# A change to a kernel

A Trainium2 kernel in raw Bass. Each change is traced through the code before it is run; then its result is given, and at the end why.

## The inputs

From the reference program:

~~~python
D_MODEL = 1024
BATCH = 1
SEQ = 512
DEPTH = 2
CHUNK = 64
HEAD_DIM = 64
ROT_DIM = HEAD_DIM // 4
ROPE_THETA = 500000.0
N_HEADS_A = 6
N_HEADS_B = 5
N_HEADS_C = 5
WIDTH_A = N_HEADS_A * HEAD_DIM
WIDTH_B = N_HEADS_B * HEAD_DIM
WIDTH_C = N_HEADS_C * HEAD_DIM
MIX_WIDTH = WIDTH_A + WIDTH_B + WIDTH_C
IDX_HEADS = 8
IDX_DIM = 64
TOPK_MAX = 256
PREV_CHUNKS = 8
BAND = (PREV_CHUNKS + 1) * CHUNK
REL_CLIP = 128
Q_BLOCK = 128
N_BRANCH = 3
FFN_HIDDEN = -(-8 * D_MODEL // (3 * 256)) * 256
RMS_EPS = 1e-6
FORGET_BIAS_LO = 2.0
FORGET_BIAS_HI = 6.0
SPLIT_SIZES = (WIDTH_A, WIDTH_A, WIDTH_A, IDX_HEADS * IDX_DIM, IDX_DIM, IDX_HEADS,
               3 * WIDTH_B, 3 * WIDTH_C, N_HEADS_C, N_BRANCH * D_MODEL)
IN_WIDTH = sum(SPLIT_SIZES)
CTX_LEN = 256
GRID_W = 64
POOL_WIDTH = 512
POOL_WINDOWS = (2, 4, 8, 16)
POOL_GROUPS = len(POOL_WINDOWS)
POOL_GC = POOL_WIDTH // POOL_GROUPS
N_HEADS = 4
V_DIM = 2 * HEAD_DIM
QK_WIDTH = N_HEADS * 2 * HEAD_DIM
ROPE_BASE = 10000.0
def setup_inputs(seed=0):
    out = dict(first_inputs(seed))
    for name, value in second_inputs(seed + 1).items():
        if name != "x":
            out[name + "_2"] = value
    return out
def setup_inputs(seed=0):
    import zlib
    import numpy as np
    out = dict(_drawn_inputs(seed))
    spreads = {}
    factors = {'ada_b': 3.679,
     'norm1_g': 4.099,
     'rel_bias': 3.373,
     'g_mix_2': 7.047,
     'g_mlp_2': 3.836,
     'lam_q2_2': 5.216,
     'g_subln_2': 8.0}
    for name, (base, spread) in spreads.items():
        noise = np.random.default_rng([zlib.crc32(name.encode()), seed]).standard_normal(out[name].shape)
        drawn = base * np.exp(spread * noise) if base else spread * noise
        out[name] = __import__('jax').numpy.asarray(drawn.astype(out[name].dtype))
    for name, factor in factors.items():
        out[name] = (out[name] * factor).astype(out[name].dtype)
    return out
~~~

## The kernel

This version passes the check below. Parts that the changes do not touch are left out, as marked.

~~~python
from contextlib import ExitStack
import numpy as np
import concourse.bass as bass
from concourse import mybir
from concourse.alu_op_type import AluOpType as ALU
F32 = mybir.dt.float32
F32R = mybir.dt.float32r
BF16 = mybir.dt.bfloat16
I32 = mybir.dt.int32
ACT = mybir.ActivationFunctionType
AX = mybir.AxisListType
P = 128
D = 1024
KT = D // P
T = 512
TT = T // P
TC = 256
TA = TC + T
HD = 64
# ... lines 20 to 24 left out
HA, HB, HC, HI = 6, 5, 5, 8
WA, WB, WC = HA * HD, HB * HD, HC * HD
OQA, OKA, OVA = 0, WA, 2 * WA
OQI = 3 * WA
# ... lines 29 to 38 left out
TQI, TKI, NT = 9, 13, 29
FCOL, WICOL = HD, 96
# ... lines 41 to 46 left out
DEPTH = 2
PAD = 8
UPAD = TA + 4 * PAD
REL_ROW = 512
SLOT = KT * 2 * P
# ... lines 52 to 60 stand in the diff
class Signal:
    def __init__(self, nc, scope, name, counts, step=1):
        self.sem, self.step, self.value = scope.enter_context(nc.semaphore(name)), step, 0
        self.counts = counts.setdefault(name, {})
    def up(self, *key):
        self.value += self.step
        self.counts[key] = self.value
        return self.sem, self.step
    def note(self, *key):
        self.counts[key] = self.value
    def at(self, *key):
        return self.sem, self.counts.get(key, self.step)
class Map:
    def __init__(self, nc, at):
        self.nc, self.at = nc, at
    def take(self, name, shape, dt=F32):
        size = int(np.prod(shape[1:])) * (2 if dt == BF16 else 4)
        t = self.nc.alloc_sbuf_tensor_at(name, shape, dt, offset=self.at)
        self.at += -(-size // 32) * 32
        return t
# ... lines 81 to 101 left out
ADA = ada_groups()
ADA_BANKS = {"start": (0, 2), "norm1": (3, 6), "norm2": (3, 6), "in1": (3, 6), "in2": (3, 6), "rope": (6, 7), "A": (6, 7), "B": (6, 7), "feed": (6, 7),
             "gm": (6, 7), "up2": (6, 7)}
ROUND = 8
TILES2 = {0: (("q", 1), ("k", 1), ("u", 3), ("u", 2)), 1: (("q", 2), ("k", 2), ("v", 1), ("p", 3)),
          2: (("p", 2), ("q", 3), ("k", 3), ("u", 1)), 3: (("u", 0), ("end", 0))}
FILL = {"index": [("A", "q", c) for c in range(3)],
# ... lines 109 to 118 stand in the diff
OUT2_AT = {3: 4, 4: 5, 7: 3, 8: 2, 9: 6, 11: 1, 13: 0}
CENTRE_IN = {("q", 2): 3, ("v", 1): 2, ("u", 0): 1}
# ... lines 121 to 126 left out
def out2_banks(n, last):
    return [(3, 4, 0, 1)[n % 4]] if last else [(3, 4, 5, 0, 1, 2)[(2 * n + s) % 6] for s in range(2)]
# ... lines 129 to 135 stand in the diff
        yield *item, FILL_BANKS[stage][n % len(FILL_BANKS[stage])]
# ... lines 137 to 148 stand in the diff
        for _ in range(done, (i + 1) * total // slots):
            next(steps)
        done = (i + 1) * total // slots
        if i == slots - 1:
            for _ in steps:
                pass
        yield
# ... lines 156 to 165 left out
    def matrix(key, w, c0, cols, kt=KT, r0=0):
# ... lines 167 to 252 left out
def program(nc, counts, a):
    tensor, vector, scalar, gpsimd, sync = nc.tensor, nc.vector, nc.scalar, nc.gpsimd, nc.sync
    scope = ExitStack()
    def signal(name, step=1):
        return Signal(nc, scope, name, counts, step)
    top = Map(nc, SBUF0)
    X = top.take("x", [P, KT, TA])
# ... lines 260 to 263 left out
    ident, perm, meanm, dup, dupperm, sel = (cst[:, n, :] for n in range(6))
    eps = top.take("eps", [P, 1])
    cond = top.take("cond", [P, KT, 32 + 3 * ROUND - 3])
    mod = top.take("mod", [P, 48, 3])
    ada_bias = top.take("ada_bias", [P, 2 * DEPTH, 48])
# ... lines 269 to 277 left out
    one = Map(nc, top.at)
    identb = one.take("identity_bf16", [P, P], BF16)
    causal = one.take("causal_bf16", [P, P], BF16)
    hh = one.take("h_hi", [P, KT, T], F32R)
    hl = one.take("h_lo", [P, KT, T], F32R)
    ropec = one.take("rope_cos", [P, T])
# ... lines 284 to 292 stand in the diff
    cond_in = tmp1.take("cond_in", [P, 3, KT])
    cond_sigmoid = tmp1.take("cond_sigmoid", [P, 3, KT])
    pos = tmp1.take("pos_int", [P, T], I32)
# ... lines 296 to 298 left out
    oh = mix.take("o_hi", [P, 8, T], F32R)
    ol = mix.take("o_lo", [P, 8, T], F32R)
    q_b = Map(nc, mix.at - 10 * 4 * T).take("q_b", [P, 2, T])
    k_b = Map(nc, mix.at - 2 * 4 * T).take("k_b", [P, 2, T])
    att = Map(nc, mix.at)
    maska = att.take("select_mask", [P, TT, T], BF16)
# ... lines 305 to 314 stand in the diff
    work_out = Map(nc, gat.at).take("squares_out", [P, 3, T])
# ... lines 316 to 346 left out
    psum = scope.enter_context(nc.psum_tensor("psum", [P, 8 * 512], F32))
    bank = [psum[:, 512 * n:512 * n + 512] for n in range(8)]
    bt = pcol[:, 2 * KT:2 * KT + NT]
    bg = pcol[:, 2 * KT + NT:]
    heads_c = slice(FCOL, FCOL + HC)
    F, z = (frow[heads_c, n, :] for n in range(2))
# ... lines 353 to 355 left out
    for n, (key, kt, cols, pieces) in enumerate(order):
        slab[key] = (n % RAW, n_split % 2, kt, cols)
# ... lines 358 to 364 stand in the diff
    tile = signal("tile_done")
    ada_row, ada_col = signal("ada_row_done"), signal("ada_columns_done")
# ... lines 367 to 377 stand in the diff
    rope_a, rope_b, gated = signal("rope_product_a"), signal("rope_product_b"), signal("gated")
    def part_of(work, n, x0, x1):
        at = 0 if work.shape[-1] == TA else TC
        return work[:, n, x0 - at:x1 - at]
    def queries(kind, t):
        return q_b[:, t, :] if kind == "B" and t < 2 else qk[:, t, :]
    def keys(kind, t):
        return k_b[:, t, :] if kind == "B" and t < 2 else qk[:, 3 + t, :]
    def values_of(kind, c):
        if kind == "B" and c < 2:
            return X[:, :, c * P:c * P + P].rearrange("p (n a) d -> p n a d", a=2)[:, :, 0, :]
        return val[:, :, c * P:c * P + P]
# ... lines 390 to 400 left out
        for n, (key, kt, cols, pieces) in enumerate(order):
# ... lines 402 to 414 left out
    def gpsimd_engine():
        used = [None, None]
        for n, (key, kt, cols, pieces) in enumerate(order):
# ... lines 418 to 424 left out
            for half, (c0, c1) in enumerate(((0, kt // 2 * cols), (kt // 2 * cols, size))):
                gpsimd.tensor_scalar(whi[:, r, c0:c1], raw[:, raw_slot, c0:c1], 1.0, 1.0, ALU.mult,
                                     ALU.mult).then_inc(*split_hi.up(*key, half))
                gpsimd.wait_ge(*split_hi.at(*key, half))
                gpsimd.tensor_tensor(wlo[:, r, c0:c1], raw[:, raw_slot, c0:c1], whi[:, r, c0:c1].bitcast(F32),
                                     ALU.subtract).then_inc(*split.up(*key, half))
            split.note(*key)
# ... lines 432 to 438 stand in the diff
            if not rounds:
                return
            def columns(r):
                layer, j = rounds[r][-1]
                tensor.wait_ge(*ada_moved.at(layer, j))
# ... lines 444 to 489 left out
        def linear(key, w, c, h, cuts, banks, rows=None, k0=0):
# ... lines 491 to 610 left out
        def turn_values(l, kind, c, bk):
            tensor.wait_ge(*moved.at(l, kind, "v", c))
            for j in range(TT):
# ... lines 614 to 634 stand in the diff
            def swap_query(n, bk):
# ... lines 636 to 683 left out
        def top(l):
            steps = ada_steps("rope", l)
            turns = iter(ROPE_ORDER)
            for n, (kind, which, c, bk) in enumerate(fill_banks("top")):
                for k, _ in enumerate(tile1(l, kind, which, c, bk)):
                    if (kind, which, c) in (("B", "v", 1), ("B", "q", 0)) and k in (0, 3, 6):
                        t = next(turns)
                        swap(qk[:, t, :], T, 4 + t // 3, (l, "A", t), perm, moved.at(l, "A", "qk"[t // 3], t % 3))
# ... lines 692 to 765 stand in the diff
            for jj in range(KT // 2):
                for br in range(3 if jj else 0):
                    w = split_slab((l, "gate", jj, br))
                    for q in range(2):
                        bk = q
                        linear((l, "gate", jj, br, q), w, q * P, (hh, hl), [(0, T)], [bk])
                        free[bk] = moved.at(l, "gate", jj, br, q)
# ... lines 773 to 781 stand in the diff
                        tensor.wait_ge(*free[bk])
# ... lines 783 to 861 left out
            def turn(u, j0):
                n, t, nk, _ = units[u]
                q, j1 = u % 2, min(j0 + 4, nk // P)
                if j0 >= j1:
                    return
                tensor.wait_ge(*normed.at(L, "2", u))
                tensor.wait_ge(*free[6])
                for j in range(j0, j1):
                    ins = tensor.transpose(bank[6][:, (j - j0) * P:(j - j0) * P + P], prob2[:, q, j * P:j * P + P], ident)
                ins.then_inc(*turned.up(L, "2", u, j0))
                turned.note(L, "2", u)
                free[6] = probt_out.at(L, "2", u, j0)
# ... lines 874 to 890 left out
                tensor.wait_ge(*squared.at(L, "head", n))
# ... lines 892 to 1071 left out
        tensor.wait_ge(*dve_misc.at("cond"))
        start = ada_steps("start")
        for _ in range(ROUND - 1):
# ... lines 1075 to 1085 left out
        units = []
# ... lines 1087 to 1091 left out
    def scalar_engine():
        def layer_columns(l):
            scalar.dma_start(pcol[:], a["cols1"][l]).then_inc(*loaded["cols"].up(l))
        scalar.dma_start(cst[:], a["consts"]).then_inc(*loaded["const"].up())
# ... lines 1096 to 1102 stand in the diff
        scalar.dma_start(ada_bias[:], a["ada_b_cols"].rearrange("l p n -> p l n")).then_inc(*loaded["ada_bias"].up())
        layer_columns(0)
        scalar.dma_start(X[:, :, TC:TA], a["x_t"].rearrange("(k p) t -> p k t", p=P)).then_inc(*loaded["x"].up())
        def ada_steps(name, l=None):
            bk, cols = ADA_BANKS[name]
            for r, slots in enumerate(ada_rounds(ADA[name if l is None else (name, l)])):
                for _ in slots:
                    yield
                scalar.wait_ge(*ada_row.at("ada", *slots[-1]))
                scalar.copy(ada_rows[:, r % 2, :], bank[bk][:, 0:256]).then_inc(*ada_moved.up(*slots[-1]))
                for slot in slots:
                    ada_moved.note(*slot)
            yield
# ... lines 1116 to 1180 left out
        def move_tile1(l, kind, which, c, bk):
# ... lines 1182 to 1189 left out
            elif which == "k":
                t0 = TILE_OF[kind, "k"] + c
                scalar.activation(keys(kind, c), bank[bk][:, :], ACT.Identity,
                                  bias=bt[:, t0:t0 + 1]).then_inc(*moved.up(*key))
            else:
# ... lines 1195 to 1201 left out
                scalar.activation(staged(kind, c), bank[bk][:, :], ACT.Identity,
                                  bias=bt[:, t0:t0 + 1]).then_inc(*moved.up(*key))
                late.append((kind, c, bk))
        def move_values1(l, kind, c, bk):
            src = bank[bk][:, :].rearrange("p (n c) -> p n c", n=TT)
            scalar.wait_ge(*turned.at(l, kind, "v", c))
            scalar.copy(values_of(kind, c), src).then_inc(*moved.up(l, kind, "vt", c))
        def forget_log(l):
            scalar.wait_ge(*dve_misc.at(l, "absf"))
            scalar.activation(F, F, ACT.Exp, scale=-1.0).then_inc(*act_misc.up(l, "expf"))
            scalar.wait_ge(*act_misc.at(l, "expf"))
# ... lines 1213 to 1223 stand in the diff
        def top(l):
            steps = ada_steps("rope", l)
            fill = fill1(l, "top")
            for n in range(len(FILL["top"])):
                for k in range(KT):
                    next(fill)
# ... lines 1230 to 1319 stand in the diff
                        g = gate_place(jj, 2 * br + q)
                        if jj == 0:
                            scalar.wait_ge(*moved.at(l, "gate", 0, br, q))
                            scalar.activation(g, g, ACT.Sigmoid).then_inc(*moved.up(l, "sigmoid", 0, br, q))
# ... lines 1324 to 1326 left out
                        scalar.activation(g, halved(q), ACT.Sigmoid,
                                          bias=bg[:, br * KT + jj * 2 + q:br * KT + jj * 2 + q + 1]).then_inc(
# ... lines 1329 to 1470 left out
            def exponential(u):
                n, t, nk, _ = units[u]
                nm, rs = stat2[:, u % 4, 0:2], stat2[:, u % 4, 2:4]
                scalar.wait_ge(*maxed.at(L, "2", u))
                if u >= 2:
                    scalar.wait_ge(*turned.at(L, "2", u - 2))
                scalar.activation(prob2[:, u % 2, 0:nk], psum[:, 0:nk], ACT.Exp, bias=nm[:, 0:1], accum_out=rs[:, 0:1])
                if u:
                    scalar.wait_ge(*normed.at(L, "2", u - 1))
                at = max(nk, 512)
                scalar.activation(second2[:, 0:nk], psum[:, at:at + nk], ACT.Exp, bias=nm[:, 1:2],
                                  accum_out=rs[:, 1:2]).then_inc(*probs.up(L, "2", u))
            def take_out(u, j0):
                n, t, nk, _ = units[u]
                j1 = min(j0 + 4, nk // P)
                if j0 >= j1:
                    return
                scalar.wait_ge(*turned.at(L, "2", u, j0))
                if j0 == 0 and u:
                    scalar.wait_ge(*weighted.at(L, "2", u - 1))
                scalar.copy(probt2[:, j0 * P:j1 * P], bank[6][:, 0:(j1 - j0) * P]).then_inc(*probt_out.up(L, "2", u, j0))
                probt_out.note(L, "2", u)
            def out(u):
                n, t, nk, is_tok = units[u]
                if t == TA // P - 1 or (not is_tok and t == 1):
                    c0, c1 = TOK if is_tok else CTX
                    scalar.wait_ge(*weighted.at(L, "2", u))
                    scalar.copy(q_t[:, n, c0:c1], bank[7][:, 0:c1 - c0]).then_inc(*moved.up(L, "o2", n, is_tok))
                    if is_tok:
                        x0 = TC if last else 0
                        scalar.wait_ge(*moved.at(L, "o2", n, 1))
                        scalar.activation(k_t[:, n, x0:TA], q_t[:, n, x0:TA], ACT.Square).then_inc(*squared.up(L, "head", n))
                        ended.append(head_norm(n))
# ... lines 1504 to 1610 left out
    def vector_engine():
# ... lines 1612 to 1624 left out
        def ada_finish(name, l=None):
# ... lines 1626 to 1807 left out
        def select(l):
# ... lines 1809 to 1813 left out
            vector.memset(maska[:, 0, 0:P], 0.0).then_inc(*dve_misc.up(l, "mask"))
            vector.wait_ge(*dve_misc.at(l, "mask"))
# ... lines 1816 to 1828 stand in the diff
                                            op1=ALU.max).then_inc(*dve_misc.up(l, "absf"))
            elif part == "sum":
                vector.wait_ge(*act_misc.at(l, "lnf"))
                vector.scalar_tensor_tensor(out=z, in0=z, scalar=0.0, in1=F, op0=ALU.min,
# ... lines 1833 to 1857 stand in the diff
                                   relt[:, 383:384].to_broadcast((P, 256))).then_inc(*dve_misc.up(l, "diagonals", h))
                vector.wait_ge(*dve_misc.at(l, "diagonals", h))
# ... lines 1860 to 1912 stand in the diff
                    g = [gate_place(jj, 2 * br + q) for br in range(3)]
                    for br in range(3):
                        vector.wait_ge(*tile.at(l, "branch", jj, q, br))
                        vector.wait_ge(*moved.at(l, "sigmoid", jj, br, q))
# ... lines 1917 to 1919 left out
                    vector.tensor_tensor(x[0], x[0], g[1], ALU.add).then_inc(*gated.up(l, jj, q, "sum"))
# ... lines 1921 to 1927 left out
        def residual(key, l, part, segs, then=()):
# ... lines 1929 to 2129 left out
            def maximum(u):
                n, t, nk, _ = units[u]
                vector.wait_ge(*scored.at(L, "2", u))
                vector.tensor_reduce(
                    stat2[:, u % 4, 0:2],
                    psum[:, 0:2 * max(nk, 512)].rearrange("p (m k) -> p m k", m=2)[:, :, 0:nk],
                    AX.X, ALU.max, negate=True).then_inc(*maxed.up(L, "2", u))
# ... lines 2137 to 2259 left out
def constants():
    ident = np.eye(P, dtype=np.float32)
# ... lines 2262 to 2266 left out
        sel[32 * g + np.arange(3 * ROUND), np.arange(3 * ROUND)] = 1.0
    consts = np.stack([ident, swap, np.full((P, P), 1.0 / D, np.float32), dup, dup @ swap, sel], 1)
# ... lines 2269 to 2277 stand in the diff
    freq = 10000.0 ** (-j / (HD // 4.0))
    angle = np.concatenate([(t // 64)[:, None] * freq, (t % 64)[:, None] * freq], -1).T
    place = np.tile(HEAD2_ROWS, P // HD)
    angle = angle[place % (HD // 2)]
    half = np.where(place < HD // 2, -1.0, 1.0)[:, None]
# ... lines 2283 to 2286 left out
            edge[:, g, 8 + e] = w / min(w, (8 - e) + w // 2)
# ... lines 2288 to 2294 stand in the diff
    def heads(o, hs):
        return [c for h in hs for c in head(o, h)]
    zero = [-1]
    cols = list(range(3 * WA)) + heads(OQI, range(HI))
# ... lines 2299 to 2352 left out
~~~

## The check

Each version is built for the chip and then run in the instruction-level simulator with its race detector on. The run must end, and the outputs must be finite and agree with the reference within bounds. A version can fail by a data race, a semaphore race, a deadlock, NaN or inf, wrong values, a read of memory that it has not written, or a refusal by the build. The simulator fills memory that was never written with NaN and refuses most reads of bytes that still belong to an earlier tile. The race detector takes semaphore waits and drains, with what follows from them, as order. Queue order serves between TensorE's matmuls and transposes, except in the row-tile case below; on another engine it does not order a compute instruction's write after an earlier compute instruction's read, whatever the distance. It also counts as data races, when nothing orders them, two engines on one PSUM bank and 32-partition quadrant, reads included; two matmuls from different row tiles of one tiling mode into one bank and quadrant; and two Pool instructions in which different Q7 cores both read or both write the same 16 partitions, the cores being counted from each operand's start partition. A wait on an engine's compute instruction covers its earlier compute instructions. Most reads of SBUF or PSUM bytes last written under another tensor's name are refused, padding included.

## Change 1, to the kernel above

~~~diff
--- before.py
+++ after.py
@@ -52,9 +52,12 @@
 RAW = 3
 SBUF0 = 16512
 KINDS = "ABC"
-HEADS = {"A": HA, "B": HB, "C": HC}
-HEAD_ORDER = {"A": tuple(range(HA)), "B": tuple(range(HB)), "C": (4, 0, 1, 2, 3)}
-LAST_VALUES = {"A": ("A", 2), "B": ("B", 1), "C": ("C", 2)}
+PAIRS = {"A": (("A", 0), ("A", 1), ("A", 2)), "B": (("B", 0), ("B", 1)), "C": (("C", 2), ("C", 0), ("C", 1))}
+BIAS_PLACE = {("B", 0): 0, ("B", 1): 1, ("B", 2): 2, ("B", 3): 3, ("B", 4): 0, ("C", 4): 1, ("C", 0): 2, ("C", 1): 3,
+              ("C", 2): 0, ("C", 3): 1}
+DIAGONALS_AT = {("A", 0): 0, ("A", 3): 1, ("A", 5): 2, ("A", 7): 3, ("B", 5): 4}
+PREPARE_AT = {("A", 2): 0, ("A", 4): 1, ("A", 6): 2, ("A", 8): 3, ("B", 6): 4}
+FORGET_LOADS_AT = {("B", 7): (4,), ("C", 1): (0, 1), ("C", 5): (2, 3)}
 BRANCH = ((0, 1, 2), (3, 4, 5), (6, 7, 5))
 CHUNKS1 = ((0, 8), (8, 8), (16, 6))
 CTX, TOK = (0, TC), (TC, TA)
@@ -109,10 +112,10 @@
         "top": [("A", which, c) for which in "vk" for c in range(3)] + [("B", "v", 0), ("B", "v", 1), ("B", "q", 0)],
         "A": [("B", "q", 1), ("B", "k", 0), ("B", "k", 1)],
         "B": ([("C", "v", c) for c in range(3)] + [("C", "q", 2), ("C", "k", 2), ("C", "q", 0), ("C", "q", 1), ("C", "k", 0),
-                                                  ("C", "fcol", 0), ("C", "k", 1)]),
+                                                  ("C", "k", 1)]),
         "C": [("gate", "", g) for g in range(6)]}
 FILL_BANKS = {"index": (7, 5, 6), "top": (0, 1, 2, 3), "A": (4, 5), "B": (4, 5), "C": (4, 5)}
-FORGET_AT = {("v", 2): "absolute", ("q", 2): "log", ("k", 2): "sum", ("k", 1): "columns"}
+FORGET_AT = {("v", 2): "absolute", ("q", 2): "log", ("k", 2): "sum", ("q", 0): "store"}
 ROPE_ORDER = (0, 3, 1, 4, 2, 5)
 STEPS2 = {"q": KT, "k": KT + 4, "u": KT, "p": 1, "v": 3 * KT, "end": 16}
 SPLIT2_AT = {0: 4, 1: 5, 2: 3, 3: 2, 6: 6, 7: 1, 10: 0}
@@ -129,7 +132,7 @@
 def steps2(head, last):
     return sum(STEPS2[kind] + (0 if last or kind not in "qu" else 4) for kind, m in TILES2[head])
 def fill_steps(stage):
-    return sum(1 if which == "fcol" else KT for _, which, _ in FILL[stage])
+    return KT * len(FILL[stage])
 def fill_banks(stage):
     n = 0
     for item in FILL[stage]:
@@ -137,12 +140,14 @@
         n += 1
 def fill_key(l, kind, which, c):
     return (l, "gate", 0, c // 2, c % 2) if kind == "gate" else (l, kind, which, c)
-def half_of(kind, h):
-    return 1 if (kind, h) == ("C", 4) else h % 2
-def out_tile(kind, h):
-    return 5 if h == 4 and kind != "A" else {"A": 0, "B": 3, "C": 6}[kind] + h // 2
-def tile_kind(kind, t):
-    return "C" if (kind, t) == ("B", 2) else kind
+def heads_of(kind, t):
+    return (("B", 4), ("C", 4)) if (kind, t) == ("C", 2) else ((kind, 2 * t), (kind, 2 * t + 1))
+def out_tile(kind, t):
+    return 5 if (kind, t) == ("C", 2) else {"A": 0, "B": 3, "C": 6}[kind] + t
+def pair_units(stage):
+    return [(p, *pair, i) for p, pair in enumerate(PAIRS[stage]) for i in range(TT)]
+def trickles(stage, s):
+    return s % 3 > 0 if stage == "A" else s > 0
 def pace(steps, total, slots):
     done = 0
     for i in range(slots):
@@ -284,9 +289,7 @@
     ropes = one.take("rope_sin", [P, T])
     pcol = one.take("layer_columns", [P, 2 * KT + NT + 3 * KT])
     wicol = one.take("index_weights", [P, TT, HI])
-    stat = one.take("softmax_stats", [P, 4, 4])
-    negsel = one.take("minus_row_select", [P, HC, P])
-    fcol = one.take("forget_columns", [P, TT, HC])
+    stat = one.take("softmax_stats", [P, 4, 8])
     bq = one.take("scaled_query_bias", [P, 3, 3])
     tmp1 = Map(nc, one.at)
     cm = tmp1.take("causal_f32", [P, P])
@@ -305,10 +308,11 @@
     staging_c = Map(nc, mix.at).take("staging_c", [P, 2, T])
     qk = att.take("qk", [P, 6, T])
     val = att.take("values", [P, TT, WA])
-    soft = att.take("softmax_buffers", [P, 8, T])
+    soft = att.take("softmax_buffers", [P, 10, T])
     relt = att.take("bias_diagonals", [P, 384])
     frow = att.take("forget", [P, 2, T])
-    alone, prob, probt, biast = (soft[:, n:n + 2, :] for n in (0, 2, 4, 6))
+    prob, probt, biast = soft[:, 0:4, :], soft[:, 4:6, :], soft[:, 6:10, :]
+    forget_rows = nc.dram_tensor("forget_rows", (DEPTH, HC, T), F32, kind="Internal").ap()
     gat = Map(nc, mix.at)
     yh = gat.take("y_hi", [P, KT, T], F32R)
     yl = gat.take("y_lo", [P, KT, T], F32R)
@@ -358,7 +362,7 @@
         n_split += key[0] != "ada"
     arrived = [signal(f"weights_arrived{r}", 16) for r in range(RAW)]
     loaded = {n: signal(f"loaded_{n}", 16) for n in
-              ("cond", "const", "causal", "ada_bias", "pos", "rope", "x", "ctx", "negsel", "cols", "diagonals", "g1",
+              ("cond", "const", "causal", "ada_bias", "pos", "rope", "x", "ctx", "forget_store", "forget_rows", "cols", "diagonals", "g1",
                "axial", "cols2", "pool", "g2")}
     stored = signal("stored", 16)
     split_hi, split = signal("weights_rounded"), signal("weights_split")
@@ -367,11 +371,11 @@
     meaned, swapped, scored, turned = (signal(n) for n in ("squares_summed", "swapped", "scored", "turned"))
     weighted, aside = signal("values_weighted"), signal("aside_done")
     moved, squared, rooted, h_hi = (signal(n) for n in ("moved_out", "squared", "rooted", "h_rounded"))
-    ada_moved, probs, probt_out, biased = (signal(n) for n in ("ada_row_out", "probabilities", "prob_t_out", "bias_made"))
+    ada_moved, probs, probt_out = (signal(n) for n in ("ada_row_out", "probabilities", "prob_t_out"))
     o_hi, hid_hi, act_misc = signal("o_rounded"), signal("hidden_rounded"), signal("act_aside")
     paired, inverted, scaled, h_lo = (signal(n) for n in ("squares_paired", "inverted", "scaled", "h_split"))
     mod_done, roped, indexed, found = (signal(n) for n in ("mod_done", "roped", "indexed", "found"))
-    padded, zeroed = signal("query_alone"), signal("other_half_zeroed")
+    zeroed = signal("other_half_zeroed")
     masked, maxed, normed, o_lo = (signal(n) for n in ("masked", "maxed", "normed", "o_split"))
     hid_lo, summed, dve_misc = signal("hidden_split"), signal("residual_added"), signal("dve_aside")
     spread = signal("root_spread")
@@ -432,7 +436,6 @@
     def tensor_engine():
         free = [dve_misc.at("init")] * 8
         tensor.wait_ge(*loaded["const"].at())
-        tensor.wait_ge(*loaded["negsel"].at())
         def ada_steps(name, l=None):
             rounds = ada_rounds(ADA[name if l is None else (name, l)])
             bk, cols = ADA_BANKS[name]
@@ -614,21 +617,9 @@
                 ins = tensor.transpose(bank[bk][:, j * P:j * P + P], staged(kind, c)[:, j * P:j * P + P], ident)
             ins.then_inc(*turned.up(l, kind, "v", c))
             free[bk] = moved.at(l, kind, "vt", c)
-        def forget_columns(l, bk):
-            tensor.wait_ge(*dve_misc.at(l, "F"))
-            tensor.wait_ge(*free[bk])
-            for j in range(TT):
-                ins = tensor.matmul(bank[bk][:, j * HC:j * HC + HC], F[:, j * P:j * P + P], ident[heads_c, heads_c],
-                                    start=j == 0, stop=j == TT - 1, skip_group_check=True)
-            ins.then_inc(*aside.up(l, "fcol"))
-            free[bk] = dve_misc.at(l, "fcol")
         def fill1(l, stage):
             for kind, which, c, bk in fill_banks(stage):
-                if which == "fcol":
-                    forget_columns(l, bk)
-                    yield
-                else:
-                    yield from tile1(l, kind, which, c, bk)
+                yield from tile1(l, kind, which, c, bk)
         def index(l):
             qi = [val[:].rearrange("p n c -> p (n c)")[:, T * n:T * n + T] for n in range(3)] + [frow[:, 0, :]]
             ki, ki_alone = soft[:, 5, :], soft[:, 6:8, :]
@@ -692,74 +683,68 @@
                 if n >= 2:
                     next(steps, None)
             finish(steps)
-        def attend(l, kind):
-            heads = HEADS[kind]
-            units = [(h, i) for h in HEAD_ORDER[kind] for i in range(TT)]
+        def attend(l, stage):
+            units = pair_units(stage)
             def scores(u):
-                h, i = units[u]
-                w, bk = (i + 1) * P, u % 2
+                _, kind, t, i = units[u]
+                w = (i + 1) * P
                 if i == 0:
-                    tensor.wait_ge(*padded.at(l, kind, h))
-                    tensor.wait_ge(*(roped.at(l, "A", 3 + h // 2) if kind == "A" else
-                                     moved.at(l, tile_kind(kind, h // 2), "k", h // 2)))
-                    if kind == "C":
-                        row_bank = 6 + u // TT % 2
-                        tensor.wait_ge(*free[row_bank])
-                        tensor.matmul(bank[row_bank][:, :], negsel[heads_c, h, :], F, start=True,
-                                      stop=True).then_inc(*aside.up(l, "nf", h))
-                        free[row_bank] = biased.at(l, u + TT - 1)
-                tensor.wait_ge(*free[bk])
-                q_ = alone[:, half_of(kind, h), i * P:i * P + P]
-                k_ = keys(kind, h // 2)[:, 0:w]
-                if kind == "A":
-                    if u == 0:
-                        tensor.wait_ge(*masked.at(l))
-                    tensor.matmul(bank[bk][:, 0:w], identb[:], maska[:, i, 0:w], start=True, stop=False)
-                    ins = tensor.matmul(bank[bk][:, 0:w], q_, k_, start=False, stop=True)
-                elif kind == "B":
-                    ins = tensor.matmul(bank[bk][:, 0:w], q_, k_, start=True, stop=True)
-                else:
-                    tensor.matmul(bank[bk][:, 0:w], q_, k_, start=True, stop=False, skip_group_check=True)
-                    ins = tensor.matmul(bank[bk][:, w - P:w], identb[:], causal[:], start=False, stop=True,
-                                        skip_group_check=True)
-                ins.then_inc(*scored.up(l, kind, u))
-                free[bk] = probs.at(l, kind, u)
-            def turn(u):
-                i, q = units[u][1], u % 2
-                tensor.wait_ge(*normed.at(l, kind, u))
+                    for which, at in (("q", t), ("k", 3 + t)):
+                        tensor.wait_ge(*(roped.at(l, "A", at) if kind == "A" else moved.at(l, kind, which, t)))
+                tensor.wait_ge(*free[0])
+                tensor.wait_ge(*free[1])
+                heads = heads_of(kind, t)
+                for m, (head_kind, _) in enumerate(heads):
+                    rows = slice(HD * m, HD * m + HD)
+                    ins = tensor.matmul(bank[m][:, 0:w], queries(kind, t)[rows, i * P:i * P + P], keys(kind, t)[rows, 0:w],
+                                        start=True, stop=head_kind == "B", skip_group_check=True)
+                if u == 0 and stage == "A":
+                    tensor.wait_ge(*masked.at(l))
+                for m, (head_kind, _) in enumerate(heads):
+                    if head_kind == "A":
+                        ins = tensor.matmul(bank[m][:, 0:w], identb[:], maska[:, i, 0:w], start=False, stop=True,
+                                            skip_group_check=True)
+                    elif head_kind == "C":
+                        ins = tensor.matmul(bank[m][:, w - P:w], identb[:], causal[:], start=False, stop=True,
+                                            skip_group_check=True)
+                ins.then_inc(*scored.up(l, stage, u))
+                free[0] = free[1] = probs.at(l, stage, u, 1)
+            def turn(u, m):
+                i, q = units[u][3], 2 * (u % 2) + m
+                tensor.wait_ge(*normed.at(l, stage, u, m))
                 tensor.wait_ge(*free[2])
                 for j in range(i + 1):
                     ins = tensor.transpose(bank[2][:, j * P:j * P + P], prob[:, q, j * P:j * P + P], ident)
-                ins.then_inc(*turned.up(l, kind, u))
-                free[2] = probt_out.at(l, kind, u)
+                ins.then_inc(*turned.up(l, stage, u, m))
+                free[2] = probt_out.at(l, stage, u, m)
             def values(u):
-                (h, i), q = units[u], u % 2
-                tensor.wait_ge(*probt_out.at(l, kind, u))
+                p, kind, t, i = units[u]
+                for m in range(2):
+                    tensor.wait_ge(*probt_out.at(l, stage, u, m))
                 if i == 0:
                     tensor.wait_ge(*free[3])
-                    if (kind, h) == ("B", 4):
-                        tensor.wait_ge(*moved.at(l, "C", "vt", 2))
+                    tensor.wait_ge(*moved.at(l, kind, "vt", t))
                 for j in range(i + 1):
-                    ins = tensor.matmul(bank[3][:, i * P:i * P + P], values_of(kind, h // 2)[:, j, :],
-                                        probt[:, q, j * P:j * P + P], start=j == 0, stop=j == i)
-                ins.then_inc(*weighted.up(l, kind, u))
+                    for m in range(2):
+                        rows = slice(HD * m, HD * m + HD)
+                        ins = tensor.matmul(bank[3][rows, i * P:i * P + P], values_of(kind, t)[:, j, rows],
+                                            probt[:, m, j * P:j * P + P], start=j == 0, stop=j == i)
+                ins.then_inc(*weighted.up(l, stage, u))
                 if i == TT - 1:
-                    free[3] = o_lo.at(l, kind, h)
-            steps = ada_steps(kind, l) if kind != "C" else iter(())
-            fill = pace(fill1(l, kind), fill_steps(kind), len(units) + 2)
-            scores(0)
-            for u in range(len(units) + 2):
-                if u == 2:
-                    values_kind, c = LAST_VALUES[kind]
-                    tensor.wait_ge(*moved.at(l, values_kind, "vt", c))
-                if u + 1 < len(units):
-                    scores(u + 1)
-                next(fill)
-                if 1 <= u <= len(units):
-                    turn(u - 1)
-                if u >= 2:
-                    values(u - 2)
-                if u % 5 in (1, 3):
+                    free[3] = o_lo.at(l, stage, p)
+            steps = ada_steps(stage, l) if stage != "C" else iter(())
+            fill = pace(fill1(l, stage), fill_steps(stage), 3 * len(units))
+            for s in range(len(units) + 1):
+                if s < len(units):
+                    scores(s)
+                for part in range(3):
+                    next(fill, None)
+                    if s:
+                        if part < 2:
+                            turn(s - 1, part)
+                        else:
+                            values(s - 1)
+                if trickles(stage, s):
                     next(steps, None)
             finish(steps)
         def branches(l):
@@ -773,9 +758,9 @@
                     tile.note("slab", l, "gate", jj, br)
                 for br in range(3):
                     if jj == 0:
-                        tensor.wait_ge(*o_lo.at(l, KINDS[br], HEAD_ORDER[KINDS[br]][-1]))
+                        tensor.wait_ge(*o_lo.at(l, KINDS[br], len(PAIRS[KINDS[br]]) - 1))
                         if br == 1:
-                            tensor.wait_ge(*o_lo.at(l, "C", 4))
+                            tensor.wait_ge(*o_lo.at(l, "C", 0))
                     hi, lo = split_slab((l, "branch", jj, br))
                     for q in range(2):
                         bk = 2 + 3 * q + br
@@ -1096,7 +1081,6 @@
         for m, name in enumerate(("c_cols", "c2_cols", "cctx_cols")):
             scalar.dma_start(cond_in[:, m, :], a[name]).then_inc(*loaded["cond"].up())
         scalar.dma_start(cm[:], a["causal"]).then_inc(*loaded["causal"].up())
-        scalar.dma_start(negsel[heads_c], a["negsel"]).then_inc(*loaded["negsel"].up())
         scalar.dma_start(pos[:], a["positions"].to_broadcast((P, T))).then_inc(*loaded["pos"].up())
         scalar.wait_ge(*dve_misc.at("init"))
         scalar.dma_start(small[:, 0, 0:2], a["rope_cols"]).then_inc(*loaded["rope"].up())
@@ -1213,11 +1197,14 @@
             scalar.activation(F, F, ACT.Ln, bias=1.0).then_inc(*act_misc.up(l, "lnf"))
         def fill1(l, stage):
             for kind, which, c, bk in fill_banks(stage):
-                for k in range(1 if which == "fcol" else KT):
+                for k in range(KT):
                     if k == 3 and late:
                         move_values1(l, *late.pop())
                     if k == 4 and kind == "C" and FORGET_AT.get((which, c)) == "log":
                         forget_log(l)
+                    if k == 4 and kind == "C" and FORGET_AT.get((which, c)) == "store":
+                        scalar.wait_ge(*dve_misc.at(l, "F"))
+                        scalar.dma_start(forget_rows[l], F).then_inc(*loaded["forget_store"].up(l))
                     if k == KT - 1:
                         move_tile1(l, kind, which, c, bk)
                     yield
@@ -1230,90 +1217,61 @@
                 if n >= 2:
                     next(steps, None)
             finish(steps)
-        def attend(l, kind):
-            heads = HEADS[kind]
-            units = [(h, i) for h in HEAD_ORDER[kind] for i in range(TT)]
-            def bias(u):
-                (h, i), q = units[u], u % 2
-                w = (i + 1) * P
-                if i == 0:
-                    scalar.wait_ge(*aside.at(l, "nf", h))
-                    if u == 0:
-                        scalar.wait_ge(*dve_misc.at(l, "fcol"))
-                        scalar.wait_ge(*maxed.at(l, "B", HB * TT - 1))
+        def attend(l, stage):
+            units = pair_units(stage)
+            def exponential(u, m):
+                _, kind, t, i = units[u]
+                w, q = (i + 1) * P, 2 * (u % 2) + m
+                scalar.wait_ge(*maxed.at(l, stage, u, m))
                 if u >= 2:
-                    scalar.wait_ge(*maxed.at(l, kind, u - 2))
-                scalar.activation(biast[:, q, 0:w], bank[6 + u // TT % 2][:, 0:w], ACT.Identity,
-                                  bias=fcol[:, i, h:h + 1]).then_inc(*biased.up(l, u))
-            def exponential(u):
-                w, q, bk = (units[u][1] + 1) * P, u % 2, u % 2
-                nm, rs = stat[:, u % 4, 0:1], stat[:, u % 4, 1:2]
-                src, scale = bank[bk][:, 0:w], 1.0 if kind == "A" else -1.0
-                scalar.wait_ge(*maxed.at(l, kind, u))
-                if u >= 2:
-                    scalar.wait_ge(*turned.at(l, kind, u - 2))
-                scalar.activation(prob[:, q, 0:w], src, ACT.Exp, bias=nm, scale=scale,
-                                  accum_out=rs).then_inc(*probs.up(l, kind, u))
-            def take_out(u):
-                w, q = (units[u][1] + 1) * P, u % 2
-                scalar.wait_ge(*turned.at(l, kind, u))
-                if u >= 2:
-                    scalar.wait_ge(*weighted.at(l, kind, u - 2))
-                scalar.copy(probt[:, q, 0:w], bank[2][:, 0:w]).then_inc(*probt_out.up(l, kind, u))
+                    scalar.wait_ge(*turned.at(l, stage, u - 2, m))
+                scalar.activation(prob[:, q, 0:w], bank[m][:, 0:w], ACT.Exp, bias=stat[:, u % 4, m:m + 1],
+                                  scale=1.0 if kind == "A" else -1.0,
+                                  accum_out=stat[:, u % 4, 2 + m:3 + m]).then_inc(*probs.up(l, stage, u, m))
+            def take_out(u, m):
+                w = (units[u][3] + 1) * P
+                scalar.wait_ge(*turned.at(l, stage, u, m))
+                if u:
+                    scalar.wait_ge(*weighted.at(l, stage, u - 1))
+                scalar.copy(probt[:, m, 0:w], bank[2][:, 0:w]).then_inc(*probt_out.up(l, stage, u, m))
             def out(u):
-                h, i = units[u]
+                p, kind, t, i = units[u]
                 if i == TT - 1:
-                    p0, t = HD * half_of(kind, h), out_tile(kind, h)
-                    scalar.wait_ge(*weighted.at(l, kind, u))
-                    scalar.copy(oh[p0:p0 + HD, t, :], bank[3][p0:p0 + HD, :]).then_inc(*o_hi.up(l, kind, h))
-            def pad(n):
-                h = HEAD_ORDER[kind][n]
-                half = half_of(kind, h)
-                p0 = HD * half
-                if kind == "A":
-                    scalar.wait_ge(*zeroed.at(l))
-                    scalar.wait_ge(*roped.at(l, "A", h // 2))
-                else:
-                    scalar.wait_ge(*moved.at(l, tile_kind(kind, h // 2), "q", h // 2))
-                if n >= 2:
-                    scalar.wait_ge(*scored.at(l, kind, TT * (n - 2) + TT - 1))
-                elif kind != "A":
-                    before = KINDS[KINDS.index(kind) - 1]
-                    scalar.wait_ge(*scored.at(l, before, HEADS[before] * TT - 1))
-                scalar.copy(alone[p0:p0 + HD, half, :],
-                            queries(kind, h // 2)[p0:p0 + HD, :]).then_inc(*padded.up(l, kind, h))
-            steps = ada_steps(kind, l) if kind != "C" else iter(())
-            fill = pace(fill1(l, kind), fill_steps(kind), len(units) + 2)
-            pad(0)
-            if kind == "A":
-                diagonals(l, 0)
-            if kind == "C":
-                bias(0)
-            for u in range(len(units) + 2):
-                if u + 1 < len(units):
-                    if kind == "B" and units[u + 1][1] == 1 and units[u + 1][0] + 1 < heads:
-                        diagonals(l, units[u + 1][0] + 1)
-                    if kind == "C":
-                        bias(u + 1)
-                if u < len(units):
-                    exponential(u)
-                    if u % TT == 1 and u // TT + 1 < heads:
-                        pad(u // TT + 1)
-                next(fill)
-                if 1 <= u <= len(units):
-                    take_out(u - 1)
-                if u >= 2:
-                    out(u - 2)
-                if u % 5 in (1, 3):
+                    scalar.wait_ge(*weighted.at(l, stage, u))
+                    scalar.copy(oh[:, out_tile(kind, t), :], bank[3][:, :]).then_inc(*o_hi.up(l, stage, p))
+            steps = ada_steps(stage, l) if stage != "C" else iter(())
+            fill = pace(fill1(l, stage), fill_steps(stage), 3 * len(units))
+            for s in range(len(units) + 1):
+                if (stage, s) in DIAGONALS_AT:
+                    diagonals(l, DIAGONALS_AT[stage, s])
+                for part in range(3):
+                    next(fill, None)
+                    if s:
+                        if part < 2:
+                            take_out(s - 1, part)
+                        else:
+                            out(s - 1)
+                    if s < len(units) and part < 2:
+                        exponential(s, part)
+                for h in FORGET_LOADS_AT.get((stage, s), ()):
+                    forget_load(l, h)
+                if trickles(stage, s):
                     next(steps, None)
             finish(steps)
+        def forget_load(l, h):
+            place = BIAS_PLACE["C", h]
+            scalar.wait_ge(*loaded["forget_store"].at(l))
+            scalar.wait_ge(*(maxed.at(l, "C", TT - 1, 1) if h in (2, 3) else
+                             maxed.at(l, "B", TT - 1, 1) if h == 4 else maxed.at(l, "B", 2 * TT - 1, 1)))
+            scalar.dma_start(biast[:, place, :],
+                             forget_rows[l, h:h + 1, :].to_broadcast((P, T))).then_inc(*loaded["forget_rows"].up(l, h))
         def diagonals(l, h):
             if h:
                 scalar.wait_ge(*dve_misc.at(l, "diagonals", h - 1))
             src = bass.AP(a["rel"].tensor, l * (HB * REL_ROW) + h * REL_ROW, [[1, P], [1, 384]])
             scalar.dma_start(relt[:], src).then_inc(*loaded["diagonals"].up(l, h))
         def branches(l):
-            scalar.wait_ge(*weighted.at(l, "C", HC * TT - 1))
+            scalar.wait_ge(*weighted.at(l, "C", len(PAIRS["C"]) * TT - 1))
             for jj in range(KT // 2):
                 for br in range(3):
                     for q in range(2):
@@ -1816,13 +1774,10 @@
             vector.memset(maska[0:CHUNK, 0, CHUNK:P], NEG).then_inc(*masked.up(l))
         def top(l):
             select(l)
-            vector.wait_ge(*masked.at(l))
-            vector.memset(alone[HD:P, 0, :], 0.0)
-            vector.memset(alone[0:HD, 1, :], 0.0).then_inc(*zeroed.up(l))
             for t in ROPE_ORDER:
                 rope(qk[:, t, :], 4 + t // 3, (l, "A", t), moved.at(l, "A", "qk"[t // 3], t % 3))
             ada_finish("rope", l)
-        def forget(l, part, bk):
+        def forget(l, part):
             if part == "absolute":
                 vector.wait_ge(*moved.at(l, "f"))
                 vector.scalar_tensor_tensor(out=F, in0=z, scalar=-1.0, in1=z, op0=ALU.mult,
@@ -1833,25 +1788,17 @@
                                             op1=ALU.subtract).then_inc(*dve_misc.up(l, "logf"))
                 vector.wait_ge(*dve_misc.at(l, "logf"))
                 vector.tensor_tensor_scan(F, small[heads_c, 8, 0:1].to_broadcast((HC, T)), z, 0.0, ALU.mult,
-                                          ALU.add).then_inc(*dve_misc.up(l, "F"))
-            elif part == "columns":
-                vector.wait_ge(*aside.at(l, "fcol"))
-                vector.tensor_copy(fcol[:].rearrange("p n h -> p (n h)"),
-                                   bank[bk][:, 0:TT * HC]).then_inc(*dve_misc.up(l, "fcol"))
+                                          ALU.subtract).then_inc(*dve_misc.up(l, "F"))
         def fill1(l, stage):
-            column_bank = None
             for kind, which, c, bk in fill_banks(stage):
-                if which == "fcol":
-                    column_bank = bk
-                for k in range(1 if which == "fcol" else KT):
+                for k in range(KT):
                     if k == 4 and kind == "C" and (which, c) in FORGET_AT:
-                        forget(l, FORGET_AT[which, c], column_bank)
+                        forget(l, FORGET_AT[which, c])
                     yield
-        def attend(l, kind):
-            heads = HEADS[kind]
-            units = [(h, i) for h in HEAD_ORDER[kind] for i in range(TT)]
+        def attend(l, stage):
+            units = pair_units(stage)
             def prepare(h):
-                bias = biast[:, h % 2, :]
+                bias = biast[:, BIAS_PLACE["B", h], :]
                 vector.wait_ge(*loaded["diagonals"].at(l, h))
                 vector.tensor_copy(bias[:, 256:512], relt[:, 256:0:-1])
                 vector.tensor_copy(bias[:, 0:256],
@@ -1860,53 +1807,55 @@
                 vector.memset(bias[0:CHUNK, 448:512], NEG).then_inc(*dve_misc.up(l, "band", h))
                 vector.wait_ge(*dve_misc.at(l, "band", h))
             def maximum(u):
-                h, i = units[u]
-                w, q, bk = (i + 1) * P, u % 2, u % 2
-                nm = stat[:, u % 4, 0:1]
-                vector.wait_ge(*scored.at(l, kind, u))
+                _, kind, t, i = units[u]
+                w, nm = (i + 1) * P, stat[:, u % 4, 0:2]
+                vector.wait_ge(*scored.at(l, stage, u))
                 if kind == "A":
-                    ins = vector.tensor_reduce(nm, bank[bk][:, 0:w], AX.X, ALU.max, negate=True)
-                else:
-                    if kind == "B":
-                        extra = biast[:, h % 2, T - w:T]
-                    else:
-                        extra = biast[:, q, 0:w]
-                        vector.wait_ge(*biased.at(l, u))
-                    ins = vector.tensor_tensor_reduce(out=bank[bk][:, 0:w], in0=bank[bk][:, 0:w], in1=extra, scale=-1.0,
-                                                      scalar=3e38, op0=ALU.add, op1=ALU.min, accum_out=nm)
-                ins.then_inc(*maxed.up(l, kind, u))
+                    vector.tensor_reduce(nm, psum[:, 0:1024].rearrange("p (m k) -> p m k", m=2)[:, :, 0:w], AX.X, ALU.max,
+                                         negate=True).then_inc(*maxed.up(l, stage, u, 0))
+                    maxed.note(l, stage, u, 1)
+                    return
+                for m, head in enumerate(heads_of(kind, t)):
+                    bias = biast[:, BIAS_PLACE[head], :]
+                    if head[0] == "C" and i == 0:
+                        vector.wait_ge(*loaded["forget_rows"].at(l, head[1]))
+                    vector.tensor_tensor_reduce(out=bank[m][:, 0:w], in0=bank[m][:, 0:w],
+                                                in1=bias[:, T - w:T] if head[0] == "B" else bias[:, 0:w], scale=-1.0,
+                                                scalar=3e38, op0=ALU.add, op1=ALU.min,
+                                                accum_out=nm[:, m:m + 1]).then_inc(*maxed.up(l, stage, u, m))
             def normalise(u):
-                w, q = (units[u][1] + 1) * P, u % 2
-                rs, rr = stat[:, u % 4, 1:2], stat[:, u % 4, 2:3]
-                vector.wait_ge(*probs.at(l, kind, u))
-                vector.reciprocal(rr, rs).then_inc(*inverted.up(l, kind, u))
-                vector.wait_ge(*inverted.at(l, kind, u))
-                vector.tensor_scalar(prob[:, q, 0:w], prob[:, q, 0:w], rr, None,
-                                     ALU.mult).then_inc(*normed.up(l, kind, u))
+                w, q = (units[u][3] + 1) * P, 2 * (u % 2)
+                rs, rr = stat[:, u % 4, 2:4], stat[:, u % 4, 4:6]
+                for m in range(2):
+                    vector.wait_ge(*probs.at(l, stage, u, m))
+                vector.reciprocal(rr, rs).then_inc(*inverted.up(l, stage, u))
+                vector.wait_ge(*inverted.at(l, stage, u))
+                for m in range(2):
+                    vector.tensor_scalar(prob[:, q + m, 0:w], prob[:, q + m, 0:w], rr[:, m:m + 1], None,
+                                         ALU.mult).then_inc(*normed.up(l, stage, u, m))
             def out(u):
-                h, i = units[u]
+                p, kind, t, i = units[u]
                 if i == TT - 1:
-                    p0, t = HD * half_of(kind, h), out_tile(kind, h)
-                    vector.wait_ge(*o_hi.at(l, kind, h))
-                    vector.tensor_tensor(ol[p0:p0 + HD, t, :], bank[3][p0:p0 + HD, :], oh[p0:p0 + HD, t, :].bitcast(F32),
-                                         ALU.subtract).then_inc(*o_lo.up(l, kind, h))
-            fill = pace(fill1(l, kind), fill_steps(kind), len(units) + 2)
-            if kind == "B":
-                prepare(0)
-            for u in range(len(units) + 2):
-                if u + 1 < len(units) and kind == "B" and units[u + 1][1] == 0:
-                    prepare(units[u + 1][0])
-                if u < len(units):
-                    maximum(u)
-                next(fill)
-                if 1 <= u <= len(units):
-                    normalise(u - 1)
-                if u >= 2:
-                    out(u - 2)
-            if kind != "C":
-                ada_finish(kind, l)
+                    t = out_tile(kind, t)
+                    vector.wait_ge(*o_hi.at(l, stage, p))
+                    vector.tensor_tensor(ol[:, t, :], bank[3][:, :], oh[:, t, :].bitcast(F32),
+                                         ALU.subtract).then_inc(*o_lo.up(l, stage, p))
+            fill = pace(fill1(l, stage), fill_steps(stage), 3 * len(units))
+            for s in range(len(units) + 1):
+                if s < len(units):
+                    maximum(s)
+                for part in range(3):
+                    next(fill, None)
+                    if part == 1 and s < len(units):
+                        normalise(s)
+                if (stage, s) in PREPARE_AT:
+                    prepare(PREPARE_AT[stage, s])
+                if s:
+                    out(s - 1)
+            if stage != "C":
+                ada_finish(stage, l)
         def branches(l):
-            vector.wait_ge(*weighted.at(l, "C", HC * TT - 1))
+            vector.wait_ge(*weighted.at(l, "C", len(PAIRS["C"]) * TT - 1))
             for jj in range(KT // 2):
                 for q in range(2):
                     x = [halved(2 + 3 * q + br) for br in range(3)]
@@ -2269,9 +2218,6 @@
     d = np.arange(P) % HD
     inv = np.where(d < 16, 500000.0 ** (-(d % 8) / 8.0), 0.0)
     sign = np.where(d < 8, -1.0, np.where(d < 16, 1.0, 0.0))
-    negsel = np.zeros((HC, HC, P), np.float32)
-    for h in range(HC):
-        negsel[h, h] = -1.0
     causal = np.where(np.arange(P)[None, :] <= np.arange(P)[:, None], 0.0, NEG)
     t = np.arange(T)
     j = np.arange(HD // 4)
@@ -2288,7 +2234,7 @@
     second = {"cos2": np.cos(angle).astype(np.float32), "sin2": (np.sin(angle) * half).astype(np.float32),
               "edge": edge}
     return {**second, "consts": np.ascontiguousarray(consts), "rope_cols": np.stack([inv, sign], 1).astype(np.float32),
-            "negsel": negsel, "causal": causal.astype(np.float32)}
+            "causal": causal.astype(np.float32)}
 def packed_columns():
     def head(o, h):
         return list(range(o + h * HD, o + h * HD + HD))
~~~

### Trace

**Step 1. The hunks, in order.**
- Constants: `PAIRS`, `BIAS_PLACE`, `DIAGONALS_AT`, `PREPARE_AT`, `FORGET_LOADS_AT` replace the head tables.
- `FILL["B"]` loses `fcol`; `FORGET_AT` gains `store`; `fill_steps` becomes KT per item; new `heads_of`, `out_tile`, `pair_units`, `trickles`.
- SBUF: `negsel` and `fcol` go, `stat` is 4×8, `soft` has 10 rows: `prob` 0:4, `probt` 4:6, `biast` 6:10. A DRAM tensor `forget_rows` is new.
- Semaphores: `negsel` becomes `forget_store` and `forget_rows`; `biased` and `padded` go.
- TensorE `attend`: two heads per unit in banks 0 and 1, transposes in bank 2, values in bank 3.
- ScalarE: F is stored to DRAM, rows are loaded back by broadcast, exponentials run per half.
- VectorE: zeroing of `alone` goes, the scan subtracts, `prepare` moves earlier, maxima run per pair in A and per head in B and C, reciprocals run per pair.
- `branches` waits on the new keys; the `negsel` input goes.

**Step 2. Unit geometry.** A has 12 units, B 8, C 12. C starts with ("C", 2), which holds heads B4 (rows 0:64) and C4 (rows 64:128), output tile 5. This agrees with the old `half_of` and `out_tile`. `branches` waits for `o_lo.at(l, "C", 0)` before branch 1, and index 0 is that pair.

**Step 3. Can the half-row score matmuls collide?** Row tile 0 writes bank 0 and row tile 64 writes bank 1, so no two row tiles share a bank. The `identb` matmul uses all 128 rows, a different tiling mode, and adds with `start=False` where the first matmul set the bits. `values` puts m=0 in partitions 0:64 and m=1 in 64:128 of bank 3. The Trainium skill's PSUM page clears bits by bank and quadrant, so the interleaved groups do not clear each other. Later `i` clears bits but not finished data.

**Step 4. Banks between engines.** Unit 0 of B: VectorE reduces bank 0, ScalarE reads bank 0 after `maxed(…,0,0)` while VectorE is in bank 1. TensorE rewrites both after `probs.at(l, stage, u, 1)`, which covers the earlier exponential. Bank 2 is held by `probt_out`, bank 3 by `o_lo`. Fill stays in 4 and 5, ada in 6 and 7.

**Step 5. Buffer reuse.** Exponential u writes `prob` slots 2(u%2)+m after `turned(u-2, m)`. `take_out` waits `weighted(u-1)` before overwriting `probt`. At a stage change, ScalarE has already waited `turned` of A's unit 11 and, in `out(11)`, `weighted(11)`. The `stat` columns return after four units. VectorE's own rewrite of `rr` is covered: it waits `probs(u)`, which ScalarE issued after `turned(u-2)`, itself after `normed(u-2)`.

**Step 6. Does a circular wait arise?** At step s TensorE does `scores(s)`, `turn(s-1,0)`, `turn(s-1,1)`, `values(s-1)`. ScalarE does take-out 0, exponential(s,0), take-out 1, exponential(s,1), out. VectorE does maximum(s), normalise(s), out(s-1). Each wait points to a lower step or an earlier place in the same step, so no cycle appears. Diagonals: load 1 at A3 needs prepare 0 at VectorE's A2; load 4 at B5 needs prepare 3 at A8. These progress.

**Step 7. Forget timing.** B's fill has 72 steps over 24 slots, three each. "absolute" is step 20 (s=2), "log" 28 (s=3), "sum" 36 (s=4, part 0), "store" 44 (s=4, part 2). Load 4 is at s=7 and waits the store. All are in order. The scan now yields the negated cumulative sum; the dropped row term is constant per softmax row, so the probabilities keep their values.

**Step 8. Bias places.** Place 0: B0, then B4 (prepare at B6, after B units 0 to 3 were covered through `probs`), then C2 after `maxed(C,3,1)`. Place 1: B1, C4 after `maxed(B,3,1)`, then C3 after `maxed(C,3,1)`. Places 2 and 3: B2 and B3, then C0 and C1 after `maxed(B,7,1)`. The destination writes are ordered.

**Step 9. Is the arrival of those rows ordered?** `loaded["forget_rows"]` is one semaphore of step 16. In layer 0, load 4 takes 16, load 0 takes 32, load 1 takes 48, load 2 takes 64, load 3 takes 80.

At C1, `for h in FORGET_LOADS_AT.get((stage, s), ())` runs `forget_load(l, 0)` and then `forget_load(l, 1)`. Between the two `dma_start` calls stand only waits on the store and on `maxed(B,7,1)`, both already met. Nothing waits for load 0 before load 1 is issued, so both are in flight.

At C unit 4, VectorE executes `vector.wait_ge(*loaded["forget_rows"].at(l, head[1]))` for head 0, value 32, before it reads place 2. Its wait for 48 stands only in the next trip, m=1, after the first reduce was issued. The count is 16 from load 4. The next 16 can come from load 0, from load 1, or from a mixture. The DMA page of the Trainium skill says completion is not FIFO per issuing engine, and warns that with two DMAs in flight on one semaphore the lower wait can pass before the earlier transfer has landed. So the wait can be met by different increments.

Could something else order it? Load 4 is safe: its value 16 is awaited at C unit 0, before ScalarE reaches C1. Loads 0 and 1 have no such separation. Loads 2 and 3 at C5 repeat the fault: unit 8 waits for 64 while both are in flight.

**Step 10. Do other shared semaphores act the same way?** `diagonals` waits for the consumption of h-1 before the next load, so one load is in flight. The three `cond` loads share the empty key, so a wait there asks for the final value. The new semaphore alone has several transfers with a wait at an intermediate value.

**Step 11. Remaining places.** `q_b` lies over `oh` tiles 6 and 7, `k_b` over `ol` 6 and 7; these are rewritten only in C, after B's scores. `gate_place` and the SBUF total are left out of print, so nothing rests on them.

**Step 12. Weighing.** Banks, pair buffers and progress hold on the printed lines. The fault is the wait for 32 on `forget_rows` with loads 0 and 1 both in flight, in layer 0's stage C. The missing order is structural and present on every run. The detector should name it as a semaphore race; a data race on place 2 is the second possibility, since the read of that row follows the same wait. The forecast is failure by a semaphore race.

Verdict before the run: it fails with a semaphore race (chance of passing: 17 in 100).

### Result

The version failed with a semaphore race.

~~~text
SemaphoreRace: DVE (I-25285) waits for semaphore $112 loaded_forget_rows >= 32, which can be met by Activation (I-21812) (incremented it to 32) and also by Activation (I-21815) (incremented it to 48): on hardware the wait may pass after either.
~~~

## Trying a fix

Step 9 found it: DVE's wait for 32 on `loaded_forget_rows` is head 0's; the Activation increments to 32 and 48 belong to loads 0 and 1, both in flight. Heads 2 and 3 repeat it at 64 and 80. Each pair needs one wait at its final count.

~~~diff
--- before.py
+++ after.py
@@ -1266,4 +1266,6 @@
             scalar.dma_start(biast[:, place, :],
                              forget_rows[l, h:h + 1, :].to_broadcast((P, T))).then_inc(*loaded["forget_rows"].up(l, h))
+            if h in (1, 3):
+                loaded["forget_rows"].note(l, h - 1)
         def diagonals(l, h):
             if h:
~~~

Heads 0 and 1 now both wait for 48, heads 2 and 3 for 80, so each wait counts every load in flight. ScalarE issues the next pair only after `maxed` of a unit behind the previous wait, so no later increment can meet it and no cycle arises. The remaining risk is a hidden second fault, such as a race on half-row matmuls or in left-out lines; a pass is more likely. Chance of passing: 77 in 100.

The patched version passed the check.

The run confirms that waiting for 48 and 80 in layer 0 closes the reported race; the patched version was not run on a chip. The patch cures the fault: VectorE now reads a row only after both loads of its pair have landed. It gives up an overlap, since head 0's first reduce also waits for load 1, and head 2's for load 3. No run tested the heads 2 and 3 part alone.

## Why change 1 failed

The rule that decides the case is in the message and in the DMA page of the Trainium skill: a wait must not be one that either of two DMAs in flight can meet. Before the change the forget bias came from a `negsel` matmul and the `fcol` columns, and on the printed lines `aside` and `biased` were raised by one compute engine each, in its own order, so a wait on them counted no DMA increments.

A chip would be exposed too: the DMA page reports stale data on trn2 when two DMAs in flight share a semaphore. VectorE could read place 2 before `forget_rows` row 0 has fully landed.

The trace in hindsight. The forecast of the trace was right, and step 9 decided it. Step 10's last sentence is false as written: `diagonals` too has several transfers with waits at intermediate values, and it is safe because only one of its loads is in flight at a time. The comparison also covers only the printed waits, since many uses of DMA semaphores are left out.

The result settles the doubt over `forget_rows`. The patched version changes only the counts that its waits ask for and passes, which supports the closures on banks, buffer reuse and progress in steps 3 to 8 within the simulator. The possible second fault, a data race on place 2, hangs on the same wait and was not reported for the patched version.

To carry over. When a change can have several DMAs in flight on one semaphore, check every wait below their total count: wait for the last one's count, have one awaited before the next is issued, or give each its own semaphore.
